# A change to a kernel

A Trainium2 kernel in Tile. Each change is traced through the code before it is run; then its result is given, and at the end why.

## The inputs

From the reference program:

~~~python
D_MODEL = 2048
BATCH = 1
SEQ = 256
DEPTH = 2
N_A_LAYERS = DEPTH // 2
N_B_LAYERS = DEPTH - N_A_LAYERS
SSM_EXPAND = 2
D_INNER = SSM_EXPAND * D_MODEL
SSM_HEAD_DIM = 64
SSM_HEADS = D_INNER // SSM_HEAD_DIM
SSM_GROUPS = 8
SSM_HEADS_PER_GROUP = SSM_HEADS // SSM_GROUPS
SSM_STATE = 128
CONV_K = 4
SSD_CHUNK = 256
CONV_DIM = D_INNER + 2 * SSM_GROUPS * SSM_STATE
A_IN_DIM = D_INNER + CONV_DIM + SSM_HEADS
GNORM_GROUPS = SSM_GROUPS
ATT_HEADS = 16
ATT_HEAD_DIM = D_MODEL // ATT_HEADS
ATT_WIDTH = ATT_HEADS * ATT_HEAD_DIM
B_IN_DIM = 2 * ATT_WIDTH
KV_DIM = 2 * ATT_WIDTH
MOBA_BLOCK = 256
MOBA_TOPK = 3
Q_CHUNK = 32
ROPE_THETA = 10000.0
EPS = 1e-5
kernel_name = "yoco_mamba2_moba_hybrid"
_drawn_inputs = setup_inputs
def setup_inputs(seed: int = 0) -> dict:
    key = jax.random.key(seed)
    ks = jax.random.split(key, 20)
    f32 = jnp.float32
    def nrm(k, shape, scale):
        return jax.random.normal(k, shape, f32) * scale
    def gain(k, shape):
        return 1.0 + 0.01 * jax.random.normal(k, shape, f32)
    dt = jnp.exp(jax.random.uniform(ks[5], (N_A_LAYERS, SSM_HEADS), f32)
                 * (math.log(0.1) - math.log(0.001)) + math.log(0.001))
    dt_bias = dt + jnp.log(-jnp.expm1(-dt))
    return {
        "x": jax.random.normal(ks[0], (BATCH, SEQ, D_MODEL), f32),
        "a_norm_g": gain(ks[1], (N_A_LAYERS, D_MODEL)),
        "a_w_in": nrm(ks[2], (N_A_LAYERS, D_MODEL, A_IN_DIM), D_MODEL ** -0.5),
        "a_conv_w": nrm(ks[3], (N_A_LAYERS, CONV_K, CONV_DIM), CONV_K ** -0.5),
        "a_conv_b": nrm(ks[4], (N_A_LAYERS, CONV_DIM), 0.01),
        "a_dt_bias": dt_bias,
        "a_A_log": jnp.log(jax.random.uniform(ks[6], (N_A_LAYERS, SSM_HEADS), f32, 1.0, 16.0)),
        "a_D": 1.0 + 0.1 * jax.random.normal(ks[7], (N_A_LAYERS, SSM_HEADS), f32),
        "a_gnorm_g": gain(ks[8], (N_A_LAYERS, D_INNER)),
        "a_w_out": nrm(ks[9], (N_A_LAYERS, D_INNER, D_MODEL), D_INNER ** -0.5),
        "kv_norm_g": gain(ks[10], (D_MODEL,)),
        "w_kv": nrm(ks[11], (D_MODEL, KV_DIM), D_MODEL ** -0.5),
        "b_norm_g": gain(ks[12], (N_B_LAYERS, D_MODEL)),
        "b_w_in": nrm(ks[13], (N_B_LAYERS, D_MODEL, B_IN_DIM), D_MODEL ** -0.5),
        "b_w_out": nrm(ks[14], (N_B_LAYERS, ATT_WIDTH, D_MODEL), ATT_WIDTH ** -0.5),
        "final_norm_g": gain(ks[15], (D_MODEL,)),
    }
def setup_inputs(seed=0):
    import zlib
    import numpy as np
    out = dict(_drawn_inputs(seed))
    spreads = {}
    factors = {'a_norm_g': 5.022,
     'a_conv_b': 5.757,
     'a_gnorm_g': 7.993,
     'kv_norm_g': 8.0,
     'b_norm_g': 8.0,
     'final_norm_g': 166.176,
     'a_D': 12.813}
    for name, (base, spread) in spreads.items():
        noise = np.random.default_rng([zlib.crc32(name.encode()), seed]).standard_normal(out[name].shape)
        drawn = base * np.exp(spread * noise) if base else spread * noise
        out[name] = __import__('jax').numpy.asarray(drawn.astype(out[name].dtype))
    for name, factor in factors.items():
        out[name] = (out[name] * factor).astype(out[name].dtype)
    return out
~~~

## The kernel

This version passes the check below. Parts that the changes do not touch are left out, as marked.

~~~python
import math
from contextlib import ExitStack
import concourse.bass as bass
import concourse.tile as tile
from concourse import mybir
from concourse._compat import with_exitstack
from concourse.masks import make_identity
F32 = mybir.dt.float32
F32R = mybir.dt.float32r
I32 = mybir.dt.int32
AF = mybir.ActivationFunctionType
OP = mybir.AluOpType
P = 128
L = 256
D = 2048
DI = 4096
CONV = 6144
NIN = 10304
G = 8
NH = 16
NEG = -1.0e30
EPS = 1e-5
RAW_BUFS = 4
HI_BUFS = 5
LOOK = 3
MAIN_BANKS = 4
LAG = 1500.0
MARGIN = 750.0
MARGIN_PE = 3000.0
ORDER = "B0 d0 C0 x0 z0 x1 z1 z3 x2 B1 z2 x3 o0 o1 C1 x4 o2 z4 x5 z5 o3 x6 z6 o10 x7 o11 o12 o21 z7 o23 o13 o22 o20 p0 p1 p2 p3".split()
LOAD = 4700.0
WRITE = 5000.0
READ = 7000.0
CALM = 7000.0
STREAM = "z7"
LULL = 1500.0
CROSS = 180.0
class Slots:
    def __init__(self, pool, sizes, banks=None):
        self.pool, self.banks, self.held = pool, banks, {}
        self.shape = {t: shape for t, (shape, _) in sizes.items()}
        self.idle = {t: list(range(n)) for t, (_, n) in sizes.items()}
    def free(self, tag):
        return len(self.idle[tag])
    def make(self, tag, i):
        return self.pool.tile(self.shape[tag], F32, name=tag, tag=f"{tag}{i}", bufs=1)
    def take(self, tag):
        assert self.idle[tag], tag
        i = self.idle[tag].pop(0)
        t = self.make(tag, i)
        self.held[t.tensor.name, t.offset] = tag, i
        if self.banks is not None:
            self.banks.add(t.tensor.name)
        return t
    def give(self, key):
        tag, i = self.held.pop(key)
        self.idle[tag].append(i)
class Parts(Slots):
    def __init__(self, pool, tag, place, shape, n):
        super().__init__(pool, {tag: (shape, n)})
        self.place, self.n, self.tile = place, n, None
    def make(self, tag, i):
        if self.tile is None:
            rows, *cols = self.shape[tag]
            self.tile = self.pool.tile([rows, self.n, *cols], F32, name=tag, tag=self.place)
        return self.tile[:, i]
class Clock:
    def __init__(self):
        self.writes, self.reads, self.last, self.banks = {}, {}, 0.0, set()
    def part(self, a):
        if a.tensor.name in self.banks:
            return a.tensor.name, 0, 0
        row = a.ap[0][0]
        first = a.offset % row if row else a.offset
        return a.tensor.name, first, first + sum(step * (n - 1) for step, n in a.ap[1:])
    def after(self, log, part, engine):
        name, lo, hi = part
        return max([end + (engine.latency if by is engine else CROSS) for x, y, end, by in log.get(name, ())
                    if x <= hi and y >= lo], default=0.0)
    def put(self, log, part, end, engine):
        name, lo, hi = part
        log[name] = [e for e in log.get(name, ()) if e[0] < lo or e[1] > hi][-7:] + [(lo, hi, end, engine)]
class Paced:
    def __init__(self, clock, engine, cost, latency):
        self.clock, self.engine, self.cost, self.latency, self.ns = clock, engine, cost, latency, 0.0
    def __getattr__(self, name):
        call = getattr(self.engine, name)
        def run(out, *args, **kw):
            c = self.clock
            ins = [c.part(a) for a in (*args, *kw.values()) if isinstance(a, bass.AP)]
            to = c.part(out)
            start = max([self.ns, c.after(c.writes, to, self), c.after(c.reads, to, self)]
                        + [c.after(c.writes, i, self) for i in ins])
            self.ns = c.last = start + self.cost(name, out, args, kw)
            c.put(c.writes, to, self.ns, self)
            for i in ins:
                c.put(c.reads, i, self.ns, self)
            return call(out, *args, **kw)
        return run
class Side:
    def __init__(self, clock, engines):
        self.gens, self.clock, self.engines = [], clock, engines
    def add(self, gen, ready=None):
        self.gens.append([gen, ready, self.clock.last])
    def advance(self, entry):
        gen, ready, _ = entry
        if ready is not None and not ready():
            return 0
        before = [e.ns for e in self.engines]
# ... lines 110 to 118 left out
    def some(self, most):
        PE = self.engines[0]
        for entry in list(self.gens):
            if most <= 0 or any(e.ns > PE.ns + LAG for e in self.engines):
                return
            if entry[2] <= PE.ns - (MARGIN_PE if getattr(entry[1], "pe", False) else MARGIN):
                most -= self.advance(entry)
    def step(self):
        return sum([self.advance(entry) for entry in list(self.gens)])
@with_exitstack
def trunk_kernel(ctx: ExitStack, tc: tile.TileContext, x, a_norm_g, a_w_in, a_conv_w, a_conv_b,
# ... lines 130 to 133 left out
    def is_ap(v):
        return isinstance(v, bass.AP)
    def pe_cost(name, out, args, kw):
        n = math.prod(out.shape[1:])
        if name == "transpose":
            return n / 1.2
        if kw["rhs"].dtype == F32R:
            return n / 2.4 + 13.5
        return 4 * n / 2.4 * (0.56 if out.shape[0] == 64 else 1.02)
    def act_cost(name, out, args, kw):
        fixed = 50.0 if args[0].tensor.name in clock.banks else 93.0
        return math.prod(out.shape[1:]) / 1.2 + fixed + 94.0 * sum(
            is_ap(kw.get(k)) for k in ("scale", "bias", "accum_out"))
    def dve_cost(name, out, args, kw):
        n = max(math.prod(a.shape[1:]) for a in (out, *filter(is_ap, args)))
        scalars = {"tensor_scalar": args[1:3], "scalar_tensor_tensor": args[1:2]}.get(name, ())
        return n / 0.96 + 69.0 + 60.0 * sum(map(is_ap, scalars))
    PE = Paced(clock, nc.tensor, pe_cost, 0.0)
    ACT = Paced(clock, nc.scalar, act_cost, 143.0)
    DVE = Paced(clock, nc.vector, dve_cost, 127.0)
    POOL, SP = nc.gpsimd, nc.sync
    def dram(t, offset, ap):
        return bass.AP(tensor=t.tensor, offset=t.offset + offset, ap=ap)
    const = ctx.enter_context(tc.tile_pool(name="const", bufs=1))
    big = ctx.enter_context(tc.tile_pool(name="big", bufs=1))
    wts = ctx.enter_context(tc.tile_pool(name="wts", bufs=RAW_BUFS))
    hbm = ctx.enter_context(tc.tile_pool(name="hbm", bufs=1, space=bass.MemoryType.DRAM))
    psum = ctx.enter_context(tc.tile_pool(name="psum", bufs=1, space=bass.MemoryType.PSUM))
    scratch = ExitStack()
    work = scratch.enter_context(tc.tile_pool(name="ssd", bufs=2, reuse_waits="tile"))
    S = [Slots(work, {"T": ([P, 512], 2), "u": ([P, 4, L], 1), "xs": ([P, 4, L], 4), "xd": ([P, 2, 512], 1),
                      "cb": ([P, 384], 4), "em": ([P, 2, 384], 4), "z": ([P, 1024], 1)})]
    banks = Slots(psum, {"s": ([P, 512], 8 - MAIN_BANKS)}, clock.banks)
    spare = Parts(big, "U", "y5", [P, 1024], 2)
    B = {}
    ctx.enter_context(tc.manual_schedule())
    side = Side(clock, [PE, ACT, DVE])
    def of(tag):
        return next(s for s in (banks, S[0], spare) if tag in s.shape)
    def can(*tags):
        def ready():
            return all(of(t).free(t) >= tags.count(t) for t in tags)
        ready.pe = "s" in tags
        return ready
    def take(tag):
        return of(tag).take(tag)
    freed = []
    def give(*tiles):
        for t in tiles:
            key = t.tensor.name, t.offset
            freed.append((next(s for s in (banks, S[0], spare) if key in s.held), key, clock.last))
    def settle(until):
        for f in [f for f in freed if f[2] <= until]:
            f[0].give(f[1])
            freed.remove(f)
    def force(until):
        settle(math.inf)
        hurry[0] = True
        while not until():
            assert side.step(), "side work waits for itself"
            settle(math.inf)
        hurry[0] = False
    def some(most):
        settle(PE.ns - MARGIN)
        side.some(most)
    def copied(t, begin=0.0, issue=700.0):
        copies[0] = max(PE.ns, copies[0], begin) + issue
        clock.put(clock.writes, clock.part(t), copies[0] + READ, POOL)
        return copies[0] + READ
    hurry = [False]
    quiet = [0.0]
    def lull(more=0.0):
        return hurry[0] or PE.ns >= quiet[0] + more
    def begun_now(begin=0.0):
        quiet[0] = max(PE.ns, quiet[0], begin) + LULL
    def make_room(tag):
        force(can(tag))
    blocks = []
    def block(w, ncols, col, ks, operand, form, evac, key):
        blocks.append(dict(w=w, ncols=ncols, col=col, ks=ks, operand=operand, form=form, evac=evac, key=key))
    units = []
    def lay_out():
        for b in blocks:
            ks = b["ks"][::16 if b["form"] == "dt" else 2]
            if b["form"] == "rows":
                units.extend([(b, k, None) for k in ks[:3]] + [(b, k, j) for j in (0, 1) for k in ks[3:]])
            else:
                units.extend((b, k, None) for k in ks)
        def late(first, n, m):
            i = next(i for i, u in enumerate(units) if u[0] is first)
            p, q = units[i:i + n], units[i + n:i + 2 * n]
            units[i:i + 2 * n] = p[:n - m] + q[:n - m] + p[n - m:] + q[n - m:]
        late(blocks[n_out], 4, 2)
        late(blocks[n_fin], 8, 2)
    RAW, HI, LO = {}, {}, {}
    loads, copies, ended = [0.0], [0.0], {}
    def load(u):
        if u >= len(units) or units[u][2] == 1:
            return
        b, k, _ = units[u]
        if b["form"] == "dt":
            t = wts.tile([P, 16, 64], F32, name="raw_dt", tag="raw")
            src = dram(b["w"], b["col"], [[b["ncols"], P], [P * b["ncols"], 16], [1, 64]])
        else:
            t = wts.tile([P, 2, 512], F32, name="raw", tag="raw")
            src = dram(b["w"], k * P * b["ncols"] + b["col"], [[b["ncols"], P], [P * b["ncols"], 2], [1, 512]])
        if u:
            SP.dma_start(t, src)
        else:
            for i in range(2):
                SP.dma_start(t[:, i, :], dram(b["w"], i * P * b["ncols"] + b["col"], [[b["ncols"], P], [1, 512]]))
        RAW[u] = t
        loads[0] = max(loads[0] + 1200.0, DVE.ns)
        clock.put(clock.writes, clock.part(t), loads[0] + LOAD, SP)
    def split(u):
        b, k, j = units[u]
        if j == 1:
            HI[u], LO[u] = HI.pop(("kept", k)), LO.pop(("kept", k))
            return lambda: None
        t = RAW.pop(u)
        if b["form"] == "dt":
            HI[u] = big.tile([P, 16, P], F32R, name="dtp", tag="y6")
            hi, lo = HI[u][:, :, :64], HI[u][:, :, 64:]
        else:
            hi = wts.tile([P, 2, 512], F32R, name="hi", tag="hi", bufs=HI_BUFS)
            lo = wts.tile([P, 2, 512], F32R, name="lo", tag="lo", bufs=HI_BUFS)
            HI[u], LO[u] = hi, lo
        if j == 0:
            HI["kept", k], LO["kept", k] = hi, lo
        ACT.ns = max(ACT.ns, ended.get(u - HI_BUFS, 0.0))
        if not u:
            def part(i):
                ACT.activation(hi[:, i, :], t[:, i, :], AF.Copy)
                DVE.tensor_sub(lo[:, i, :], t[:, i, :], hi[:, i, :].bitcast(F32))
            return part
        ACT.activation(hi, t, AF.Copy)
        return lambda: DVE.tensor_sub(lo, t, hi.bitcast(F32))
    accs = {}
    def bank(name):
        t = psum.tile([P, 512], F32, name=name, tag="mm", bufs=MAIN_BANKS)
        clock.banks.add(t.tensor.name)
        return t
    def products(u):
        b, k, row = units[u]
        acc = accs.setdefault(id(b), {})
        if b["form"] == "dt":
            ps, w = bank("ps_dt"), HI.pop(u)
            for i in range(16):
                PE.matmul(ps, lhsT=w[:, i, :], rhs=b["operand"](i), start=i == 0, stop=i == 15)
            b["evac"](ps)
            some(4)
            return
        hi, lo, k0, k1 = HI.pop(u), LO.pop(u), b["ks"][0], b["ks"][-1]
        last = k + 1 == k1
        rows = (0, 1) if row is None else (row,)
        for j in rows:
            if k == k0:
                acc[j] = bank("ps")
            for i in range(2):
                xo = b["operand"](k + i)
                first, end = k + i == k0, k + i == k1
                xh, xl = xo[:, j * P:(j + 1) * P], xo[:, L + j * P:L + (j + 1) * P]
                PE.matmul(acc[j], lhsT=xh, rhs=hi[:, i, :], start=first, stop=False)
                PE.matmul(acc[j], lhsT=xl, rhs=hi[:, i, :], start=False, stop=False)
                PE.matmul(acc[j], lhsT=xh, rhs=lo[:, i, :], start=False, stop=end)
                if not end:
                    some(2)
            if last:
                b["evac"](acc[j], j)
            if u < 8:
                next(prep, None)
            some(2)
    turned = [0]
    def turn(ps, t, rows=None):
        if rows is not None:
            ACT.activation(ps, ps, AF.Copy, scale=rows[:, t:t + 1])
        if t == 0:
            make_room("U")
            st["U"] = take("U")
            turned[0] += 1
            st["D"] = hbm.tile([L, 512], F32, name="turned", tag=f"D{turned[0] % 2}")
        make_room("T")
        T, U, D = take("T"), st["U"], st["D"]
        DVE.transpose(T.rearrange("p (q j l) -> p q j l", q=4, j=4), ps.rearrange("p (j q l) -> p q j l", q=4, j=4))
        SP.dma_start(D[t * P:(t + 1) * P, :], T)
        written = DVE.ns + WRITE
        freed.append((S[0], (T.tensor.name, T.offset), written))
        if t:
            for q in range(4):
                src = bass.AP(tensor=D.tensor, offset=D.offset + q * P, ap=[[512, 32], [32 * 512, 8], [1, P]])
                POOL.dma_start(U[32 * q:32 * q + 32].rearrange("p (b c) -> p b c", b=8), src)
            begun_now(written)
            return U, copied(U, written, 4 * 600.0)
        return U, None
    def by_channel(U):
        return U.rearrange("p (b j l) -> p j b l", b=8, j=4)
    def in_32s(a):
        return a.rearrange("p j (b l) -> p j b l", l=32)
    ga = const.tile([16, P], F32, name="ga", tag="c1")
    SP.dma_start(ga, dram(a_norm_g, 0, [[P, 16], [1, P]]))
    xl = [big.tile([P, D], F32, name=f"xl{t}", tag=f"y{4 + t}") for t in range(2)]
    xv = x[0].rearrange("(t p) d -> p t d", p=P)
    def load_x(h):
        for t in range(2):
            SP.dma_start(xl[t][:, h * 512:(h + 1) * 512], xv[:, t, h * 512:(h + 1) * 512])
    load_x(0)
    ident = const.tile([P, P], F32, name="ident")
    make_identity(nc, ident)
    em = take("em")
    vec = em[:112, 1, :P]
    row = 0
    for src, n in ((a_conv_b, 48), (a_gnorm_g, 32), (kv_norm_g, 16), (b_norm_g, 16)):
        POOL.dma_start(vec[row:row + n, :], dram(src, 0, [[P, n], [1, P]]))
        row += n
    cwr = em[:, 0, :256].rearrange("p (a b) -> p a b", a=2)[:96]
    POOL.dma_start(cwr, dram(a_conv_w, 0, [[P, 96], [96 * P, 2], [1, P]]))
    dta = const.tile([64, 2], F32, name="dta")
    POOL.dma_start(dta[:, 0:1], dram(a_dt_bias, 0, [[1, 64], [1, 1]]))
    POOL.dma_start(dta[:, 1:2], dram(a_A_log, 0, [[1, 64], [1, 1]]))
    dr = const.tile([32, 2], F32, name="dr")
    POOL.dma_start(dr, dram(a_D, 0, [[2, 32], [1, 2]]))
    tri = const.tile([P, 384], F32, name="tri", tag="c0")
    POOL.memset(tri, 1.0)
    for c in (0, 256):
        POOL.affine_select(out=tri[:, c:c + P], in_=tri[:, c:c + P], compare_op=OP.is_ge, fill=0.0, base=0,
                           pattern=[[1, P]], channel_multiplier=-1)
    def rsqrt(t, count):
        v, h, y, a = (t[:, i, :] for i in range(4))
        DVE.tensor_scalar(v, v, 1.0 / count, EPS, op0=OP.mult, op1=OP.add)
        if DVE.ns > PE.ns:
            yield
        DVE.tensor_scalar(y.bitcast(I32), v.bitcast(I32), 1, None, op0=OP.logical_shift_right)
        DVE.tensor_scalar(h, v, -0.5, None, op0=OP.mult)
        if DVE.ns > PE.ns:
            yield
        DVE.tensor_scalar(y.bitcast(I32), y.bitcast(I32), -1, 0x5F3759DF, op0=OP.mult, op1=OP.add)
        if DVE.ns > PE.ns:
            yield
        for _ in range(3):
            DVE.tensor_mul(a, y, y)
            if DVE.ns > PE.ns:
                yield
            DVE.tensor_mul(a, a, h)
            if DVE.ns > PE.ns:
                yield
            DVE.scalar_tensor_tensor(y, a, 1.5, y, op0=OP.add, op1=OP.mult)
            if DVE.ns > PE.ns:
                yield
    def root(t, count):
        v, h, y, a = (t[:, i, :] for i in range(4))
        DVE.tensor_scalar(v, v, 1.0 / count, EPS, op0=OP.mult, op1=OP.add)
        ACT.activation(h, v, AF.Sqrt)
        DVE.reciprocal(y, h)
        DVE.tensor_mul(a, y, y)
        DVE.tensor_mul(a, a, v)
        DVE.tensor_scalar(a, a, -0.5, 1.5, op0=OP.mult, op1=OP.add)
        DVE.tensor_mul(y, y, a)
    ones = const.tile([P, 2], F32, name="ones")
    DVE.memset(ones[:, 0:1], 1.0)
    ACT.activation(ones[:, 1:2], ones[:, 0:1], AF.Sqrt)
    ss = const.tile([P, 2, 4], F32, name="ss")
    early = big.tile([P, 2, 1024], F32, name="early", tag="y6")
    DVE.memset(early[:, 0, 512:512 + P], 1.0)
    warm = take("s")
    def warm_up():
        w = early[:, 0, 512:512 + P]
        PE.matmul(warm.rearrange("p (a c) -> p a c", a=4), lhsT=w, rhs=w[:, None, :].to_broadcast([P, 4, P]),
                  start=True, stop=True)
    warm_up()
    g_a = const.tile([P, 16], F32, name="g_a")
    pa = take("s")
    PE.transpose(pa[:, :16], ga, ident[:16, :16])
    ACT.activation(g_a, pa[:, :16], AF.Copy)
    banks.give((pa.tensor.name, pa.offset))
    warm_up()
    nt = const.tile([P, 4, 2], F32, name="r0")
    r0 = nt[:, 2, :]
    r0h = const.tile([P, 2], F32, name="r0h")
    def squares(h):
        ACT.activation(early[:, 0, :512], xl[0][:, h * 512:(h + 1) * 512], AF.Square, accum_out=ss[:, 0, h:h + 1])
        v = xl[1][:, h * 512:(h + 1) * 512]
        DVE.scalar_tensor_tensor(early[:, 1, :512], v, 1.0, v, op0=OP.mult, op1=OP.mult, accum_out=ss[:, 1, h:h + 1])
    def first_norm():
        DVE.tensor_reduce(nt[:, 0, :], ss, axis=mybir.AxisListType.X, op=OP.add)
        root(nt, D)
        DVE.tensor_scalar(r0h, r0, 0.5, None, op0=OP.mult)
    gv = const.tile([P, 112], F32, name="gv")
    cbias = const.tile([P, 48], F32, name="cbias")
    g_gn, g_kv, g_b = gv[:, 48:80], gv[:, 80:96], gv[:, 96:112]
    dw = em[:32, 1, P:2 * P].rearrange("p (a b) -> p a b", a=2)
    Dv = const.tile([P, 32], F32, name="Dv")
    cw = const.tile([P, 192], F32, name="cw")
    negA = const.tile([64, 1], F32, name="negA")
    def parameters():
        p = take("s")
        PE.transpose(p[:, 0:32], dw.rearrange("p a b -> p (a b)"), ident[:32, :32])
        PE.transpose(p[:, 128:224], cwr[:, 0, :], ident[:96, :96])
        PE.transpose(p[:, 224:320], cwr[:, 1, :], ident[:96, :96])
        PE.transpose(p[:, 320:432], vec, ident[:112, :112])
        ACT.activation(Dv, p[:, 0:32], AF.Copy)
        ACT.activation(cw, p[:, 128:320], AF.Copy, scale=0.5)
        ACT.activation(gv, p[:, 320:432], AF.Copy)
        give(p, em)
        DVE.tensor_scalar(cbias, gv[:, 0:48], 0.5, None, op0=OP.mult)
        ACT.activation(negA, dta[:, 1:2], AF.Exp)
        DVE.tensor_scalar(negA, negA, -1.0, None, op0=OP.mult)
    def operand(dst, v, gain):
        ACT.activation(dst[:, :L], v, AF.Copy, scale=gain)
        DVE.scalar_tensor_tensor(dst[:, L:], v, gain, dst[:, :L].bitcast(F32), op0=OP.mult, op1=OP.subtract)
    def operands(dst, v, n=L):
        ACT.activation(dst[:, :, :n], v, AF.Copy)
        DVE.tensor_sub(dst[:, :, n:], v, dst[:, :, :n].bitcast(F32))
    hT = big.tile([P, 16, 2 * L], F32R, name="hT", tag="op")
    yn = {}
    st = {}
    when = {}
    def h_gen():
        for k in range(16):
            p = take("s")[:, :L]
            for t in range(2):
                PE.transpose(p[:, t * P:(t + 1) * P], xl[t][:, k * P:(k + 1) * P], ident)
            operand(hT[:, k, :], p, g_a[:, k:k + 1])
            st["h", k] = True
            banks.give((p.tensor.name, p.offset))
            yield
    def dt_evac(ps):
        w = big.tile([P, 5, L], F32, name="dtw", tag="y7")
        v, t, t2 = (w[0:64, i, :] for i in range(3))
        ACT.activation(t, ps[0:64, L:], AF.Copy)
        DVE.tensor_copy(t2, ps[64:128, :L])
        DVE.tensor_add(v, ps[0:64, :L], t)
        DVE.tensor_add(v, v, t2)
        make_room("s")
        p = take("s")[:, :L]
        for i in range(2):
            PE.transpose(p[:, i * P:(i + 1) * P], r0[:, i:i + 1].to_broadcast([P, P]), ident)
        DVE.tensor_mul(v, v, p[0:64])
        give(p)
        DVE.tensor_scalar(v, v, dta[:, 0:1], None, op0=OP.add)
        side.add(dt_gen(w))
    def dt_gen(w):
        u, m, e, s, s2 = (w[0:64, i, :] for i in range(5))
        DVE.scalar_tensor_tensor(m, u, -1.0, u, op0=OP.mult, op1=OP.min)
        yield
        ACT.activation(e, m, AF.Exp)
        yield
        DVE.tensor_scalar(m, e, 2.0, None, op0=OP.add)
        DVE.reciprocal(s2, m)
        DVE.tensor_mul(s, e, s2)
        yield
        DVE.tensor_mul(s2, s, s)
        DVE.tensor_scalar(m, s2, 1.0 / 17, None, op0=OP.mult)
        for n in range(7, 0, -1):
            DVE.scalar_tensor_tensor(m, m, 1.0 / (2 * n + 1), s2, op0=OP.add, op1=OP.mult)
            if n % 2:
                yield
        DVE.scalar_tensor_tensor(m, m, 1.0, s, op0=OP.add, op1=OP.mult)
        DVE.tensor_scalar(e, u, 0.0, None, op0=OP.max)
        dt = s2
        DVE.scalar_tensor_tensor(dt, m, 2.0, e, op0=OP.mult, op1=OP.add)
        yield
        a, b = m, e
        DVE.tensor_scalar(b, dt, negA, None, op0=OP.mult)
        POOL.memset(u, 1.0)
        yield
        DVE.tensor_tensor_scan(a, u, b, 0.0, OP.mult, OP.add)
        yield
        AC = hbm.tile([64, L], F32, name="AC")
        POOL.dma_start(AC, a)
        st["AC"] = AC
        b = w[:, 2, :]
        DVE.tensor_copy(b[64:128, :], a)
        DVE.tensor_copy(b[0:64, :], dt)
        yield DVE.ns + 3000.0
        yield can("s")
        p = take("s")[:, :L].rearrange("p (t c) -> p t c", t=2)
        for t in range(2):
            PE.transpose(p[:, t, :], b[:, t * P:(t + 1) * P], ident)
        yield
        dal = const.tile([P, 2, P], F32, name="dal", tag="c1")
        ACT.activation(dal, p, AF.Copy)
        give(p)
        st["dal"] = dal
    def conv_gen(U, there, c, key, group=None):
        yield there
        yield can("u", "xs")
        u, v = take("u"), take("xs")
        ACT.activation(in_32s(u), by_channel(U), AF.Copy)
        give(U)
        yield
# ... lines 524 to 535 left out
        DVE.scalar_tensor_tensor(v, u, 1.0, v, op0=OP.add, op1=OP.mult)
# ... lines 537 to 541 left out
        U = u.rearrange("p j l -> p (j l)")
# ... lines 543 to 545 left out
        X = hbm.tile([P, 1024], F32, name="turned_x", tag=f"X{group % 2}")
        SP.dma_start(X, U)
        written = DVE.ns + WRITE
        for b in range(4):
            src = bass.AP(tensor=X.tensor, offset=X.offset + b * L, ap=[[1024, 32], [32 * 1024, 4], [1, L]])
            POOL.dma_start(U[32 * b:32 * b + 32].rearrange("p (a c) -> p a c", a=4), src)
        yield copied(U, written, 4 * 600.0)
# ... lines 553 to 561 left out
    def conv_evac(c, key, group=None):
        def evac(ps, t):
            U, there = turn(ps, t, r0)
            if t:
                side.add(conv_gen(U, there, c, key, group))
        return evac
    def cb_gen(q):
        B, C = st.pop(("B", q)), st.pop(("C", q))
# ... lines 570 to 580 left out
    def c_evac(q):
        base = conv_evac(40 + 4 * q, ("C", q))
        def evac(ps, t):
            base(ps, t)
            if t:
                side.add(cb_gen(q), lambda: ("B", q) in st and ("C", q) in st)
        return evac
    def em_gen(g, j):
        c = 4 * g + j
        E = take("em")
        AC = st["AC"]
        R = bass.AP(tensor=AC.tensor, offset=AC.offset + 2 * c * L, ap=[[0, P], [L, 2], [1, L]])
# ... lines 593 to 608 left out
    def y_gen(g):
# ... lines 610 to 613 left out
        Q = []
        for i in (0, 2):
            q = take("s").rearrange("p (j l) -> p j l", j=2)
            Q.append(q)
            for j in (i, i + 1):
                E = st.pop(("em", g, j))
# ... lines 620 to 641 left out
        st["n", g] = 4
        if g not in (1, 3):
            give(z)
    def norm_gen(g):
# ... lines 646 to 650 left out
        s = big.tile([P, 4, L], F32, name="squares", tag=f"y{g % 5}")
# ... lines 652 to 657 left out
        for t in range(2):
            PE.transpose(p[:, t, :], s[:, 0, t * P:(t + 1) * P], ident)
        yield
        v = const.tile([P, 4, 2], F32, name=f"nt{g % 2}")
# ... lines 662 to 667 left out
        R = take("s")[:, :L]
        for t in range(2):
            PE.transpose(R[:, t * P:(t + 1) * P], r[:, t:t + 1].to_broadcast([P, P]), ident)
        yield
        for j in range(4):
# ... lines 673 to 675 left out
        yn[g] = big.tile([P, 4, 2 * L], F32R, name=f"yn{g}", tag=f"y{g % 5}")
# ... lines 677 to 681 left out
    def z_gen(U, there, g):
        yield there
        if g in (1, 3):
            yield lambda: g == 1 or st.get(("n", 1)) == 4
            z = big.tile([P, 1024], F32, name=f"z{g}", tag="y4")
# ... lines 687 to 691 left out
        DVE.scalar_tensor_tensor(z, z, 1.0, U, op0=OP.add, op1=OP.mult)
        give(U)
        st["z", g] = z
    def z_evac(g):
        def evac(ps, t):
            U, there = turn(ps, t, r0h)
            if t:
                side.add(z_gen(U, there, g))
        return evac
    def x_evac(g):
        base = conv_evac(4 * g, ("xs", g), g)
        def evac(ps, t):
            base(ps, t)
            if not t:
                return
            for j in range(4):
                side.add(em_gen(g, j), lambda: "AC" in st and can("em")() and lull())
            side.add(y_gen(g))
            side.add(norm_gen(g), lambda: st.get(("n", g)) == 4)
        return evac
    def h_op(k):
        return hT[:, k, :]
    def open_b():
        force(lambda: not side.gens)
        scratch.close()
        p = scratch.enter_context(tc.tile_pool(name="att", bufs=2, reuse_waits="tile"))
# ... lines 718 to 720 left out
        B["x1T"] = [p.tile([P, 8, L], F32, name=f"x1T{i}", tag=f"V{i}", bufs=1) for i in range(2)]
        cs = p.tile([P, 2, L], F32, name="cs", bufs=1)
        POOL.dma_start(cs, rope_cs)
        B["cs"] = cs
        negm = const.tile([P, L], F32, name="negm", tag="c1")
# ... lines 726 to 729 left out
    def x1_load(t):
        for n in range(4):
            yield lambda: lull(LULL) and ("o", n) in st and can("T")()
            x1, w, c = B["x1"][t], take("T"), slice(n * 512, (n + 1) * 512)
            POOL.dma_start(w, xv[:, t, c])
            begun_now()
            yield copied(w)
            DVE.tensor_add(x1[:, c], x1[:, c], w)
            give(w)
            st["x1", t] = n
    def x1_gen(n):
        p, x1 = B["p"], B["x1"]
        for k in range(4 * n, 4 * n + 4):
            yield can("s")
            q = take("s")[:, :L]
            for t in range(2):
                PE.transpose(q[:, t * P:(t + 1) * P], x1[t][:, k * P:(k + 1) * P], ident)
            if k < 4 * n + 2:
                t = k - 4 * n
# ... lines 749 to 754 left out
            w = B["x1T"][k // 8][:, k % 8, :]
            ACT.activation(w, q, AF.Copy)
            give(q)
            operand(B["kvop"][:, k, :], w, g_kv[:, k:k + 1])
            st["kv", k] = True
    def out_evac(n, first, last):
        def evac(ps, t):
            if "x1" not in B:
                B["x1"] = [big.tile([P, D], F32, name=f"x1{i}", tag=f"y{7 - i}") for i in range(2)]
            v = B["x1"][t][:, n * 512:(n + 1) * 512]
            if first:
                ACT.activation(v, ps, AF.Copy)
                if t:
                    st["o", n] = True
# ... lines 769 to 771 left out
            DVE.tensor_add(v, ps, v)
            if t == 0 or not last:
                return
            if n == 0:
                B["kvop"] = big.tile([P, 16, 2 * L], F32R, name="kvop", tag="op")
            side.add(x1_gen(n))
            if n == 3:
                side.add(r1_gen())
                B["K"] = [big.tile([P, 8, L], F32, name=f"K{i}", tag=f"y{4 + i}") for i in range(2)]
        return evac
    def r1_gen():
        yield lambda: all(("squares", n, t) in st for n in range(4) for t in range(2))
        p = B["p"]
        r1 = p.tile([P, 4, 2], F32, name="r1", bufs=1)
# ... lines 786 to 789 left out
        r1h = p.tile([P, 2], F32, name="r1h", bufs=1)
        DVE.tensor_scalar(r1h, r1, 0.5, None, op0=OP.mult)
        B["r1h"] = r1h
        yield can("s")
        R = take("s")[:, :L]
        for t in range(2):
            PE.transpose(R[:, t * P:(t + 1) * P], r1[:, t:t + 1].to_broadcast([P, P]), ident)
        yield
        rB = const.tile([P, L], F32, name="rB", tag="c0")
        ACT.activation(rB, R, AF.Copy)
        give(R)
        yield
        csr = p.tile([P, 2, L], F32, name="csr", bufs=1)
        DVE.tensor_mul(csr, B["cs"], rB[:, None, :].to_broadcast([P, 2, L]))
        B["csr"] = csr
        bop = [big.tile([P, 4, 2 * L], F32R, name=f"bop{i}", tag=f"y{i}") for i in range(4)]
# ... lines 806 to 814 left out
        B["V"] = [p.tile([P, 2, 1024], F32, name=f"V{i}", tag=f"V{i}", bufs=1) for i in range(2)]
# ... lines 816 to 833 left out
    def rope(dst, u, cs):
        tmp = take("T")
        t, dst = in_32s(tmp.rearrange("p (h l) -> p h l", h=2)), in_32s(dst)
        cos, sin = (in_32s(cs[:, i:i + 1, :]).to_broadcast([P, 2, 8, 32]) for i in range(2))
        DVE.tensor_mul(t[0:64], u[64:128], sin[64:128])
        DVE.tensor_mul(t[64:128], u[0:64], sin[0:64])
        DVE.tensor_mul(dst, u, cos)
        DVE.tensor_add(dst, dst, t)
        give(tmp)
    class Half:
        def __init__(self, U, i, left):
            self.U, self.heads, self.left = U, by_channel(U)[:, 2 * i:2 * i + 2], left
        def read(self):
            self.left[0] -= 1
            if not self.left[0]:
                give(self.U)
    def two(U):
        left = [2]
        return [Half(U, i, left) for i in range(2)]
    def k_evac(n):
        def gen(half, there, h):
            yield there
            yield can("T")
            rope(B["K"][h // 8][:, h % 8:h % 8 + 2, :], half.heads, B["csr"])
            half.read()
            st["k", h] = True
        def evac(ps, t):
            U, there = turn(ps, t)
            if t:
                for i, half in enumerate(two(U)):
                    side.add(gen(half, there, 4 * n + 2 * i), lambda: "csr" in B)
        return evac
    def v_evac(n):
        def evac(ps, t):
            if "V" not in B:
                force(lambda: "V" in B)
            ACT.activation(B["V"][n // 2][:, t, n % 2 * 512:(n % 2 + 1) * 512], ps, AF.Copy,
                           scale=B["r1h"][:, t:t + 1])
            if n == 3 and t:
                B["oop"] = big.tile([P, 16, 2 * L], F32R, name="oop", tag="op")
        return evac
    scale = float(P) ** -0.5
    def att_gen(half, there, h0):
# ... lines 877 to 913 left out
        W = take("PT")
        DVE.transpose(W.rearrange("p e l -> p (e l)").rearrange("p (b k l) -> p k b l", b=4, k=6),
                      E.rearrange("p e (k b l) -> p (e k) b l", k=3, b=4))
        X = hbm.tile([P, 768], F32, name="turned_E", tag=f"E{h0 // 2 % 2}")
        SP.dma_start(X, W.rearrange("p e l -> p (e l)"))
        written = DVE.ns + WRITE
        freed.append((S[0], (W.tensor.name, W.offset), written))
        for b in range(4):
            src = bass.AP(tensor=X.tensor, offset=X.offset + b * 192, ap=[[768, 32], [32 * 768, 4], [1, 192]])
            POOL.dma_start(E[32 * b:32 * b + 32].rearrange("p e l -> p (e l)").rearrange("p (a c) -> p a c", a=4), src)
        yield copied(E, written, 4 * 600.0)
        Wk = E.rearrange("p e l -> p (e l)").rearrange("p (a e k l) -> p e k a l", a=4, e=2, k=3)
        give(m)
        yield can("s")
        o = take("s").rearrange("p (e l) -> p e l", e=2)
        for e in range(2):
            PE.matmul(o[:, e, :].rearrange("p (k a l) -> p k a l", k=2, a=4), lhsT=Vh[e][:, 0, :], rhs=Wk[:, e, 0:2],
                      start=True, stop=False)
            PE.matmul(o[:, e, P:L].rearrange("p (a l) -> p a l", a=4), lhsT=Vh[e][:, 1, :], rhs=Wk[:, e, 2],
                      start=False, stop=True)
        give(E)
        yield
        if ("gate", h0) not in st:
            yield can("q")
            z = take("q")
            ACT.activation(z, o, AF.Copy)
            give(o)
            o = z
            yield lambda: ("gate", h0) in st
        gate = st.pop(("gate", h0))
        DVE.tensor_mul(gate.heads, in_32s(o), gate.heads)
        give(o)
        yield
        operands(in_32s(B["oop"][:, h0:h0 + 2, :]), gate.heads, 8)
        gate.read()
        st["op", h0] = st["op", h0 + 1] = True
    def q_evac(n):
        def evac(ps, t):
            U, there = turn(ps, t)
            if t:
                for i, half in enumerate(two(U)):
                    side.add(att_gen(half, there, 4 * n + 2 * i))
        return evac
    def gate_gen(U, there, n):
        yield there
        for c in (slice(0, 512), slice(512, 1024)):
            yield can("T")
            th = take("T")
            ACT.activation(th, U[:, c], AF.Tanh, scale=0.5)
            yield
            DVE.scalar_tensor_tensor(U[:, c], th, 1.0, U[:, c], op0=OP.add, op1=OP.mult)
            give(th)
        for i, half in enumerate(two(U)):
            st["gate", 4 * n + 2 * i] = half
    def zb_evac(n):
        def evac(ps, t):
            U, there = turn(ps, t)
            if t:
                side.add(gate_gen(U, there, n))
        return evac
    def b_op(k):
        return B["bop"][k // 4][:, k % 4, :]
    for n in range(4):
        block(w_kv, 2 * D, 512 * n, range(16), lambda k: B["kvop"][:, k, :], "x", k_evac(n), "kv")
    for n in range(4):
        block(w_kv, 2 * D, D + 512 * n, range(16), lambda k: B["kvop"][:, k, :], "x", v_evac(n), "kv")
    for kind, n in ("z0", "q0", "q1", "q2", "z1", "q3", "z2", "z3"):
        n = int(n)
        if kind == "q":
            block(b_w_in, 2 * D, 512 * n, range(16), b_op, "x", q_evac(n), "b")
        else:
            block(b_w_in, 2 * D, D + 512 * n, range(16), b_op, "x", zb_evac(n), "b")
    def fin_add(n, t, ps):
        v = B["x1"][t][:, n * 512:(n + 1) * 512]
        DVE.tensor_add(v, ps, v)
        make_room("T")
        s = take("T")
        ACT.activation(s, v, AF.Square, accum_out=ss[:, t, n:n + 1])
        give(s)
        return v
    def fin_evac(n):
        def evac(ps, t):
            if n == 1 and t == 0:
                ACT.activation(ones[:, 1:2], ones[:, 0:1], AF.Sqrt)
            if n == 0 and t == 0:
                B["gf"] = big.tile([P, D], F32, name="gf", tag="y0")
                POOL.dma_start(B["gf"], dram(final_norm_g, 0, [[0, P], [1, D]]))
            v = fin_add(n, t, ps)
            DVE.tensor_mul(v, v, B["gf"][:, n * 512:(n + 1) * 512])
        return evac
    def fin_part():
        p = B["p"].tile([P, 2], F32, name="part", bufs=1)
        DVE.tensor_reduce(p, ss[:, :, 0:3], axis=mybir.AxisListType.X, op=OP.add)
        DVE.tensor_scalar(p, p, 1.0 / D, EPS, op0=OP.mult, op1=OP.add)
        B["part"] = p
    def last_evac(ps, t):
        if t == 0:
            fin_part()
        o, gf = B["x1"][t], B["gf"]
        v, v2 = o[:, 1536:1792], o[:, 1792:]
        DVE.tensor_add(v, ps[:, :256], v)
        DVE.tensor_add(v2, ps[:, 256:], v2)
        make_room("T")
        sq, w = take("T"), B["p"].tile([P, 7], F32, name="sfin", bufs=2)
        s, s2, b, m, h, y, a = (w[:, i:i + 1] for i in range(7))
        ACT.activation(sq[:, :256], v, AF.Square, accum_out=s)
        DVE.scalar_tensor_tensor(sq[:, 256:], v2, 1.0, v2, op0=OP.mult, op1=OP.mult, accum_out=s2)
        give(sq)
        DVE.scalar_tensor_tensor(b, s2, 1.0 / D, B["part"][:, t:t + 1], op0=OP.mult, op1=OP.add)
        ACT.activation(y, s, AF.Sqrt, bias=b, scale=1.0 / D)
        DVE.scalar_tensor_tensor(m, s, 1.0 / D, b, op0=OP.mult, op1=OP.add)
        DVE.tensor_scalar(h, m, -0.5, None, op0=OP.mult)
        DVE.reciprocal(y, y)
        DVE.scalar_tensor_tensor(a, y, h, y, op0=OP.mult, op1=OP.mult)
        DVE.scalar_tensor_tensor(y, a, 1.5, y, op0=OP.add, op1=OP.mult)
        for engine, c, e in ((DVE, 0, 256), (ACT, 256, 1024), (DVE, 1024, 1536), (None, 1536, 2048)):
            if engine is ACT:
                ACT.activation(o[:, c:e], o[:, c:e], AF.Copy, scale=y)
            elif engine is DVE:
                DVE.tensor_scalar(o[:, c:e], o[:, c:e], y, None, op0=OP.mult)
            else:
                DVE.scalar_tensor_tensor(o[:, c:e], o[:, c:e], y, gf[:, c:e], op0=OP.mult, op1=OP.mult)
            SP.dma_start(dram(out, t * P * D + c, [[D, P], [1, e - c]]), o[:, c:e])
    n_fin = len(blocks)
    for n in range(4):
        block(b_w_out, D, 512 * n, range(16), lambda k: B["oop"][:, k, :], "rows" if n == 3 else "x",
              last_evac if n == 3 else fin_evac(n), "op")
    names = {id(blocks[i]): name for i, name in names.items()}
    lay_out()
    first_p = next(i for i, u in enumerate(units) if u[0] is blocks[n_out])
    prep = h_gen()
    for h in range(1, 3):
        load(2 * h - 2)
        load(2 * h - 1)
        load_x(h)
    part = split(0)
    for i in range(2):
        next(prep)
        if not i:
            warm_up()
        part(i)
    next(prep)
    banks.give((warm.tensor.name, warm.offset))
    load(4)
    begun = 1
    for u in range(len(units)):
        while begun <= min(u + (1 if u < 7 else u - 5 if u < 7 + LOOK else LOOK), len(units) - 1):
            split(begun)()
            load(begun + RAW_BUFS)
            if begun == 1:
                load_x(3)
            begun += 1
        if u in (1, 3, 5, 6):
            squares(u // 2)
        if u == 7:
            first_norm()
        if u == 2:
            DVE.tensor_copy(dw, dr[:, :, None].to_broadcast([32, 2, 64]))
        if u == 7:
            parameters()
        b, k, _ = units[u]
        need = b["key"], k + (15 if b["form"] == "dt" else 1)
        if need not in st:
            force(lambda: need in st)
        if u == first_p + 4:
            open_b()
        products(u)
        ended[u] = PE.ns
        if k + 2 > b["ks"][-1]:
            st["done", names.get(id(b))] = True
    scratch.close()
_INS = ['x', 'a_norm_g', 'a_w_in', 'a_conv_w', 'a_conv_b', 'a_dt_bias', 'a_A_log', 'a_D', 'a_gnorm_g', 'a_w_out',
        'kv_norm_g', 'w_kv', 'b_norm_g', 'b_w_in', 'b_w_out', 'final_norm_g']
_OUTS = [((1, 256, 2048), 'float32')]
def _rope_table():
    import numpy as _np
    f = _np.float32
    inv = f(10000.0) ** (-_np.arange(0, 128, 2, dtype=f) / f(128))
    ang = _np.arange(256, dtype=f)[:, None] * inv[None, :]
    cos, sin = _np.cos(ang).T, _np.sin(ang).T
    return _np.ascontiguousarray(_np.stack([_np.concatenate([cos, cos]), _np.concatenate([sin, -sin])], axis=1),
                                 dtype=f)
def kernel(**inputs):
    import numpy as _np
    import concourse.bacc as _bacc
    import concourse.tile as _tile
    from concourse import mybir as _mybir
    from concourse.bass_utils import run_bass_kernel_spmd as _run
    nc = _bacc.Bacc("TRN2", target_bir_lowering=False, num_devices=1)
    arrays, args = {}, []
    named = [(name, _np.ascontiguousarray(inputs[name])) for name in _INS] + [("rope_cs", _rope_table())]
    for name, a in named:
        arrays[f"in_{name}_dram"] = a
        args.append(nc.dram_tensor(f"in_{name}_dram", a.shape, _mybir.dt.from_np(a.dtype), kind="ExternalInput").ap())
    for i, (shape, dtype) in enumerate(_OUTS):
        dt = _mybir.dt.from_np(_np.dtype(dtype))
        args.append(nc.dram_tensor(f"out_{i}_dram", shape, dt, kind="ExternalOutput").ap())
    with _tile.TileContext(nc) as tc:
        trunk_kernel(tc, *args)
    r = _run(nc, [arrays], core_ids=[0])
    got = tuple(r.results[0][f"out_{i}_dram"] for i in range(len(_OUTS)))
    return got[0]
~~~

## The check

Each version is built for the chip and then run in the instruction-level simulator with its race detector on. The run must end, and the outputs must be finite and agree with the reference within bounds. A version can fail by a data race, a semaphore race, a deadlock, NaN or inf, wrong values, a read of memory that it has not written, or a refusal by the build. The simulator fills memory that was never written with NaN and refuses most reads of bytes that still belong to an earlier tile. Tile gives a tile its slot at its first write; tiles of one tag take their slots in the order in which the code first writes them, while other ready work may be reordered; a deadlock over slots is found when the kernel is built.

## Change 1, to the kernel above

~~~diff
--- before.py
+++ after.py
@@ -242,6 +242,8 @@
         else:
             for i in range(2):
                 SP.dma_start(t[:, i, :], dram(b["w"], i * P * b["ncols"] + b["col"], [[b["ncols"], P], [1, 512]]))
+                if not i:
+                    SP.dma_start(ga, dram(a_norm_g, 0, [[P, 16], [1, P]]))
         RAW[u] = t
         loads[0] = max(loads[0] + 1200.0, DVE.ns)
         clock.put(clock.writes, clock.part(t), loads[0] + LOAD, SP)
@@ -330,13 +332,12 @@
     def in_32s(a):
         return a.rearrange("p j (b l) -> p j b l", l=32)
     ga = const.tile([16, P], F32, name="ga", tag="c1")
-    SP.dma_start(ga, dram(a_norm_g, 0, [[P, 16], [1, P]]))
     xl = [big.tile([P, D], F32, name=f"xl{t}", tag=f"y{4 + t}") for t in range(2)]
     xv = x[0].rearrange("(t p) d -> p t d", p=P)
-    def load_x(h):
+    def load_x(lo, hi):
         for t in range(2):
-            SP.dma_start(xl[t][:, h * 512:(h + 1) * 512], xv[:, t, h * 512:(h + 1) * 512])
-    load_x(0)
+            SP.dma_start(xl[t][:, lo:hi], xv[:, t, lo:hi])
+    load_x(0, 256)
     ident = const.tile([P, P], F32, name="ident")
     make_identity(nc, ident)
     em = take("em")
@@ -400,12 +401,12 @@
         PE.matmul(warm.rearrange("p (a c) -> p a c", a=4), lhsT=w, rhs=w[:, None, :].to_broadcast([P, 4, P]),
                   start=True, stop=True)
     warm_up()
+    warm_up()
     g_a = const.tile([P, 16], F32, name="g_a")
     pa = take("s")
     PE.transpose(pa[:, :16], ga, ident[:16, :16])
     ACT.activation(g_a, pa[:, :16], AF.Copy)
     banks.give((pa.tensor.name, pa.offset))
-    warm_up()
     nt = const.tile([P, 4, 2], F32, name="r0")
     r0 = nt[:, 2, :]
     r0h = const.tile([P, 2], F32, name="r0h")
@@ -1026,7 +1027,7 @@
         DVE.reciprocal(y, y)
         DVE.scalar_tensor_tensor(a, y, h, y, op0=OP.mult, op1=OP.mult)
         DVE.scalar_tensor_tensor(y, a, 1.5, y, op0=OP.add, op1=OP.mult)
-        for engine, c, e in ((DVE, 0, 256), (ACT, 256, 1024), (DVE, 1024, 1536), (None, 1536, 2048)):
+        for engine, c, e in ((DVE, 0, 512), (ACT, 512, 1024), (DVE, 1024, 1536), (None, 1536, 2048)):
             if engine is ACT:
                 ACT.activation(o[:, c:e], o[:, c:e], AF.Copy, scale=y)
             elif engine is DVE:
@@ -1042,10 +1043,13 @@
     lay_out()
     first_p = next(i for i, u in enumerate(units) if u[0] is blocks[n_out])
     prep = h_gen()
-    for h in range(1, 3):
-        load(2 * h - 2)
-        load(2 * h - 1)
-        load_x(h)
+    load(0)
+    load_x(256, 512)
+    load(1)
+    load_x(512, 1024)
+    load(2)
+    load(3)
+    load_x(1024, 1536)
     part = split(0)
     for i in range(2):
         next(prep)
@@ -1061,7 +1065,7 @@
             split(begun)()
             load(begun + RAW_BUFS)
             if begun == 1:
-                load_x(3)
+                load_x(1536, 2048)
             begun += 1
         if u in (1, 3, 5, 6):
             squares(u // 2)
~~~

### Trace

1. The diff, hunk by hunk.
 - `load`: in the `u == 0` branch, after the first of the two half loads of `raw`, `SP.dma_start(ga, dram(a_norm_g, ...))` is added. It touches `ga`, `[16, 128]` F32, pool `const`, tag `c1`.
 - Preamble: the same `SP.dma_start(ga, ...)` is removed from just after the `ga` tile call. `load_x(h)` becomes `load_x(lo, hi)`, and `load_x(0)` becomes `load_x(0, 256)`. These touch `xl[0]` (tag `y4`) and `xl[1]` (tag `y5`).
 - `warm_up()`: the second call moves from after the `g_a` copy to directly after the first. It touches the bank held by `warm`.
 - `last_evac`: the column bounds become 0–512 on DVE and 512–1024 on ACT.
 - Start of the main part: a two-trip loop becomes `load(0)`, `load_x(256, 512)`, `load(1)`, `load_x(512, 1024)`, `load(2)`, `load(3)`, `load_x(1024, 1536)`.
 - Main loop: `load_x(3)` becomes `load_x(1536, 2048)`.

2. The moved write of `ga`: is `load(0)` reached before the first read of `ga`? The reads of the name are `PE.transpose(pa[:, :16], ga, ident[:16, :16])` and no other in the printed lines. That statement stands at the top level of `trunk_kernel`, after `g_a = const.tile(...)` and `pa = take("s")`. It is inside no generator and no function, so it is issued as the body runs past it.

3. The calls of `load` that are printed are the new `load(0)` to `load(3)`, then `load(4)`, then `load(begun + RAW_BUFS)` in the main loop. All of them stand after `lay_out()`, which comes after the `block(...)` calls. The transpose stands hundreds of lines earlier.
 An earlier call could not issue the DMA either: `load` begins `if u >= len(units) or units[u][2] == 1: return`, and `units = []` is filled only by `lay_out()`. So before `lay_out()` any `load(0)` would return at `0 >= 0`.

4. The resulting order, by hand:
 - `ga = const.tile(...)`: no slot, no bytes.
 - `load_x(0, 256)`, `make_identity`, parameter DMAs, `tri`, memsets.
 - `warm_up()` twice.
 - `PE.transpose(pa[:, :16], ga, ...)` reads `ga`.
 - `ACT.activation(g_a, pa[:, :16], AF.Copy)` copies the result.
 - After `lay_out()`, `load(0)`: first half of `raw`, then the DMA into `ga`.
 The read comes before the only write.

5. Could the scheduler put the DMA ahead of the read? Tile takes its dependencies from the access history in code order. A read followed by a write is a write-after-read pair, so the DMA would be ordered after the transpose, never before it. `ctx.enter_context(tc.manual_schedule())` is entered above both. Nothing in the printed code creates the opposite edge, and such an edge would contradict the recorded one.

6. Could something else have filled those bytes? `ga` has tag `c1`, as do `dal` in `dt_gen` and `negm` in `open_b`. Both are made later: `dal` once side work runs after products, `negm` from `u == first_p + 4`. So at the transpose the slot of tag `c1` has no earlier owner. A tile gets its slot at its first write, and `ga` has had none. The transpose therefore asks for data that no instruction has written under that name. If bytes were read at all they would be unwritten ones, which the simulator holds as NaN. The fault lies at the read itself, ahead of any number that follows from it.

7. The split x loads: do the first reads find their columns? `h_gen` at k = 0 and 1 transposes columns 0–127 and 128–255, written by `load_x(0, 256)`. k = 2 reads 256–383, written by `load_x(256, 512)`, which is issued before the third `next(prep)`. `products` advances `prep` twice per unit in units 0 to 7, since `rows` is `(0, 1)` there.
 Unit 0 then reaches k = 3 and 4 (columns 384–639), with columns up to 1536 already issued. k = 12 begins at column 1536. Its load is issued when `begun == 1`, in the trip `u = 0`, before `products(0)`. `squares(0)` at `u == 1` reads 0–511 and `squares(3)` at `u == 6` reads 1536–2047; both are covered. The pieces 0–256, 256–512, 512–1024, 1024–1536 and 1536–2048 tile the 2048 columns without a gap.

8. The raw loads: four of them before the first `split(0)`, then `load(4)` after it. `RAW_BUFS` is 4, and `split(0)` reads unit 0's tile before the fifth is written, as before. The count closes at 4 of 4 slots.

9. The warm-up matmuls: both write the whole bank `warm` with `start=True, stop=True`, and the operand `early[:, 0, 512:640]` is set by `DVE.memset` beforehand. Both come from TensorE with the full array, and the Trainium skill's tensor engine page has MATMULs complete in program order. `warm` is given back only after the third call, in the `part` loop. This place closes.

10. `last_evac`: the pieces 0–512, 512–1024, 1024–1536 and 1536–2048 cover each column once. Each is scaled by `y` in place and stored by its own DMA. Columns below 1536 were already multiplied by `gf` in `fin_evac`; the last piece multiplies by it here. The operands are SBUF F32 with a `[P, 1]` scalar, the same form on wider slices. This closes.

11. Lines left out, such as those in `conv_gen` and `open_b`, run after the transpose and cannot supply `ga` earlier. The omitted lines 130 to 133 precede the making of `ga` itself.

12. Weighing: one fault, certain on every schedule. The sole write of `ga` moved into `load(0)`, behind `lay_out()`, while the transpose that reads it stayed in the preamble. The other hunks close. The forecast is a read of memory that was never written, met at `PE.transpose(pa[:, :16], ga, ...)`. A refusal at build time because the tile has no slot, or NaN reported downstream, are the less likely labels for the same fault.

Verdict before the run: it reads memory that it has not written, or goes out of bounds (chance of passing: 3 in 100).

### Result

The version produced NaN or inf.

~~~text
NonfiniteError: s_109 has 2048 nan elements, 100%
~~~

## Trying a fix

Step 6 found this fault. The message's 2048 NaN elements, 100%, match `pa[:, :16]`, 128 × 16, in an `s` bank. The repair puts the transpose and its copy behind `load(0)`; moving these readers keeps the new DMA order.

~~~diff
--- before.py
+++ after.py
@@ -404,8 +404,4 @@
     warm_up()
     g_a = const.tile([P, 16], F32, name="g_a")
-    pa = take("s")
-    PE.transpose(pa[:, :16], ga, ident[:16, :16])
-    ACT.activation(g_a, pa[:, :16], AF.Copy)
-    banks.give((pa.tensor.name, pa.offset))
     nt = const.tile([P, 4, 2], F32, name="r0")
     r0 = nt[:, 2, :]
@@ -1051,4 +1047,8 @@
     load(3)
     load_x(1024, 1536)
+    pa = take("s")
+    PE.transpose(pa[:, :16], ga, ident[:16, :16])
+    ACT.activation(g_a, pa[:, :16], AF.Copy)
+    banks.give((pa.tensor.name, pa.offset))
     part = split(0)
     for i in range(2):
~~~

`load(0)` now writes `ga` before the transpose, and `g_a` is filled before the first `next(prep)` reads it. No printed line takes an `s` bank between the old place and the new one, so `warm`, `pa` and `h_gen` take the four banks in the same order. `dal` and `negm` claim `c1` later. The remaining risk is a shifted modelled time that changes the pacing of side work, which is small because readiness is still tested. Chance of passing: 93 in 100.

The patched version passed the check.

The run confirms that `ga` written before its transpose removes the NaN; the patched version was not run on a chip. The patch cures the fault and adds no needless order. It gives up no part of the change: the DMA of `ga` stays behind the first half of `raw`. The four lines could also stand directly after `load(0)`. The other hunks passed only together, so none is proven alone.

## Why change 1 failed

The deciding rule comes from the checker's description: the simulator fills memory that was never written with NaN. A read that precedes a tile's only write in code order keeps that place. In the starting kernel the DMA right after the `ga` tile call protected these lines.

A chip would be harmed too, by the code: `g_a` would come from whatever bytes lay there, and `operand` scales all of `hT` by it (not run).

The trace in hindsight. The cause was right, but the kind of failure was not: an unwritten read was forecast and NaN was reported. Steps 3 to 6 decided it.

Step 6 is false in "The fault lies at the read itself, ahead of any number": the read ran and the report is of NaN elements. Step 12 is false in ranking "NaN reported downstream" among "the less likely labels". Step 10 is false in "wider slices": the DVE piece grew from 256 to 512 columns, the ACT piece shrank from 768 to 512.

The result settles that the build did not refuse a tile read before its first write. The patched version keeps the split x loads, the warm-up calls and the new bounds, so those doubts close in the simulator only.

To carry over. When a change moves a DMA load into a helper that is called later, find the first call of that helper that issues the load and check that every read of the loaded tile comes after it in code order. An unwritten tile may build and show itself only as NaN in the reader's output.
